# A change to a kernel

A Trainium2 kernel in Tile. Each change is traced through the code before it is run; then its result is given, and at the end why.

## The inputs

From the reference program:

~~~python
D_MODEL = 1024
BATCH = 1
SEQ = 2048
DEPTH = 1
ATT_HEADS = 16
ATT_KV_HEADS = 4
ATT_HEAD_DIM = 64
ATT_W = ATT_HEADS * ATT_HEAD_DIM
KV_W = ATT_KV_HEADS * ATT_HEAD_DIM
WINDOW = 128
BLOCK = 128
ROPE_THETA = 10000.0
SSD_HEADS = 8
SSD_HEAD_DIM = 64
SSD_W = SSD_HEADS * SSD_HEAD_DIM
SSD_GROUPS = 2
SSD_HPG = SSD_HEADS // SSD_GROUPS
SSD_STATE = 128
SSD_CONV = 5
CHUNK = 128
N_DIR = 2
XBC_W = SSD_W + 2 * SSD_GROUPS * SSD_STATE
MEM_LEN = 256
MEM_HEADS = 4
MEM_HEAD_DIM = 128
MEM_W = MEM_HEADS * MEM_HEAD_DIM
MIX_W = ATT_W + SSD_W + MEM_W
SPLIT_SIZES = (ATT_W, KV_W, KV_W, ATT_W, SSD_W, XBC_W, N_DIR * SSD_HEADS, MEM_W, MEM_W)
IN_W = ATT_W + 2 * KV_W + ATT_W + SSD_W + XBC_W + N_DIR * SSD_HEADS + 2 * MEM_W
EPS = 1e-6
kernel_name = "hymba_style_bidir_swa_ssd_memxattn_layer"
_drawn_inputs = setup_inputs
def setup_inputs(seed: int = 0) -> dict:
    key = jax.random.key(seed)
    ks = jax.random.split(key, 20)
    f32 = jnp.float32
    x = jax.random.normal(ks[0], (BATCH, SEQ, D_MODEL), f32)
    mem = jax.random.normal(ks[1], (BATCH, MEM_LEN, D_MODEL), f32)
    norm_mem_w = 1.0 + 0.02 * jax.random.normal(ks[2], (D_MODEL,), f32)
    norm_in_w = 1.0 + 0.02 * jax.random.normal(ks[3], (DEPTH, D_MODEL), f32)
    w_in = jax.random.normal(ks[4], (DEPTH, D_MODEL, IN_W), f32) * D_MODEL ** -0.5
    attn_sink = 0.5 * jax.random.normal(ks[5], (DEPTH, ATT_HEADS), f32)
    conv_w = jax.random.normal(ks[6], (DEPTH, SSD_CONV, XBC_W), f32) * SSD_CONV ** -0.5
    conv_b = 0.01 * jax.random.normal(ks[7], (DEPTH, XBC_W), f32)
    u = jax.random.uniform(ks[8], (DEPTH, N_DIR, SSD_HEADS), f32)
    dt0 = jnp.exp(u * (math.log(0.1) - math.log(0.001)) + math.log(0.001))
    dt_bias = dt0 + jnp.log(-jnp.expm1(-dt0))
    a_log = jnp.log(jax.random.uniform(ks[9], (DEPTH, N_DIR, SSD_HEADS), f32,
                                       minval=1.0, maxval=16.0))
    d_skip = 1.0 + 0.1 * jax.random.normal(ks[10], (DEPTH, SSD_HEADS), f32)
    ssd_norm_w = 1.0 + 0.02 * jax.random.normal(ks[11], (DEPTH, SSD_W), f32)
    w_mem_kv = jax.random.normal(ks[12], (DEPTH, D_MODEL, 2 * MEM_W), f32) * D_MODEL ** -0.5
    w_out = jax.random.normal(ks[13], (DEPTH, MIX_W, D_MODEL), f32) * MIX_W ** -0.5
    norm_out_w = 1.0 + 0.02 * jax.random.normal(ks[14], (D_MODEL,), f32)
    return {"x": x, "mem": mem, "norm_mem_w": norm_mem_w, "norm_in_w": norm_in_w,
            "w_in": w_in, "attn_sink": attn_sink, "conv_w": conv_w, "conv_b": conv_b,
            "dt_bias": dt_bias, "a_log": a_log, "d_skip": d_skip, "ssd_norm_w": ssd_norm_w,
            "w_mem_kv": w_mem_kv, "w_out": w_out, "norm_out_w": norm_out_w}
def setup_inputs(seed=0):
    import zlib
    import numpy as np
    out = dict(_drawn_inputs(seed))
    spreads = {}
    factors = {'norm_mem_w': 8.0,
     'norm_in_w': 4.575,
     'attn_sink': 8.0,
     'conv_b': 61.448,
     'd_skip': 28.024,
     'ssd_norm_w': 51.672,
     'norm_out_w': 8.258}
    for name, (base, spread) in spreads.items():
        noise = np.random.default_rng([zlib.crc32(name.encode()), seed]).standard_normal(out[name].shape)
        drawn = base * np.exp(spread * noise) if base else spread * noise
        out[name] = jnp.asarray(drawn.astype(out[name].dtype))
    for name, factor in factors.items():
        out[name] = (out[name] * factor).astype(out[name].dtype)
    return out
~~~

## The kernel

This version passes the check below. Parts that the changes do not touch are left out, as marked.

~~~python
from contextlib import ExitStack
import numpy as np
import concourse.bass as bass
import concourse.tile as tile
from concourse import mybir
from concourse.masks import make_identity
from concourse._compat import with_exitstack
F32 = mybir.dt.float32
F32R = mybir.dt.float32r
AF = mybir.ActivationFunctionType
ALU = mybir.AluOpType
PSUM = bass.MemoryType.PSUM
DRAM = bass.MemoryType.DRAM
P = 128
L = 2048
D = 1024
KT = D // P
NB = L // P
CH = 512
NPER = L // CH
NG = 4
NV = 272
MEM = 256
XW = CH + P
EPS = 1e-6
NEG = -1.0e30
WO1 = 9
WO_K = (0, 1, 2, 3, 12, 13, 14, 15, 8, 9, 10, 11, 4, 5, 6, 7)
T_K, T_XBC, T_Z, T_QM, T_GM = 16, 18, 26, 30, 34
def as32(ap):
    return ap.bitcast(F32)
def as32r(ap):
    return ap.bitcast(F32R)
@with_exitstack
def layer(ctx: ExitStack, tc: tile.TileContext, a: dict):
    nc = tc.nc
    def pool(name, bufs=1, space=None, stack=ctx, side="left"):
        kw = {} if space is None else {"space": space}
        return stack.enter_context(tc.tile_pool(name=name, bufs=bufs, side=side,
                                                reuse_waits="pool" if space == DRAM else "tile", **kw))
    const = pool("const")
    dram = pool("dram", space=DRAM)
# ... lines 43 to 46 left out
    sp = pool("sp")
    rx = ExitStack()
    st_ = pool("st_", stack=rx, side="right")
    wsp = pool("wsp", 3)
    wx = ExitStack()
    xhl = pool("xhl", 8, stack=wx)
    misc = pool("misc", 1, stack=wx)
    k_d = dram.tile([2, P, 2, L], F32, name="k_d")
    q_d = [dram.tile([2, P, 2, CH], F32, name=f"q_d{i}") for i in range(2)]
    xn_d = dram.tile([KT, P, L], F32, name="xn_d")
    xbc_d = dram.tile([8, P, L], F32, name="xbc_d")
    z_d = dram.tile([4, P, L], F32, name="z_d")
    y_d = dram.tile([4, P, L], F32, name="y_d")
    st_d = dram.tile([NB, 2, P, 512], F32, name="st_d")
    hb_d = dram.tile([NB, P, 512], F32, name="hb_d")
    f_d = dram.tile([NB * 16, P], F32, name="f_d")
    ef_d = dram.tile([NB * 16, P], F32, name="ef_d")
    mk_d = dram.tile([4, P, 2 * MEM], F32, name="mk_d")
    v_d = dram.tile([NB, P, 256], F32, name="v_d")
    mv_d = dram.tile([2, 2, P, 512], F32, name="mv_d")
    xr_d = dram.tile([NB, P, D], F32, name="xr_d")
    mix_d = dram.tile([16, P, L], F32, name="mix_d")
    turn = {"s": 0, "t": 0, "o": 0}
    until = {"s": [0.0] * 2, "t": [0.0] * 2, "o": [0.0]}
    def bank(pl, name):
        if name in turn:
            until[name][turn[name] % len(until[name])] = clock[0] + 3.0
            turn[name] += 1
        return pl.tile([P, 512], F32, name=name)
    def slot(name, n=1):
        while True:
            u = until[name]
            t = max(u[(turn[name] + i) % len(u)] for i in range(n))
            if t <= clock[0]:
                return
            yield max(t - clock[0], 0.1)
    def reads(name, us, back=1):
        u = until[name]
        u[(turn[name] - back) % len(u)] = clock[0] + us
    tc_order = ctx.enter_context(tc.manual_schedule(engines={mybir.EngineType.PE}))
    clock = [0.0]
    queues = {"att": [], "mem": [], "ssd": [], "inc": [], "fwd": []}
    limits = {"att": 3, "mem": 1, "ssd": 1, "inc": 1, "fwd": 1}
    active = {k: [] for k in queues}
    held = {"pm": 8, "pt": 3, "kst": 2}
    class Task:
        def __init__(self, gen):
            self.gen, self.ready, self.done = gen, 0.0, False
    def spawn(kind, gen):
        t = Task(gen)
        queues[kind].append(t)
        return t
    def advance(kind, t):
        try:
            t.ready = next(t.gen) + clock[0]
        except StopIteration:
            t.done = True
            active[kind].remove(t)
    def tick():
        for kind, q in queues.items():
            for t in list(active[kind]):
                if t.ready <= clock[0]:
                    advance(kind, t)
            while q and len(active[kind]) < limits[kind]:
                t = q.pop(0)
                active[kind].append(t)
                advance(kind, t)
    def idle(until):
        while clock[0] < until:
            tick()
            later = [t.ready for ts in active.values() for t in ts if t.ready > clock[0]]
            now = any(t.ready <= clock[0] for ts in active.values() for t in ts)
            if not now:
                clock[0] = min(later + [until])
    def need(*tasks):
        while not all(t.done for t in tasks):
            idle(clock[0] + 0.1)
    def main(gen):
        while True:
            try:
                next(gen)
            except StopIteration as e:
                return e.value
            tick()
    def take(what, n):
        while held[what] < n:
            yield 0.5
        held[what] -= n
    def mm(out, lhsT, rhs, start, stop):
        n = rhs.free_size()
        if rhs.dtype == F32R:
            clock[0] += 0.212 if n <= 160 else max(n, 256) * 0.000422
        else:
            clock[0] += max(n, 128) * 0.00167 * (0.5 if lhsT.free_size() <= 64 else 1.0)
        nc.tensor.matmul(out, lhsT=lhsT, rhs=rhs, start=start, stop=stop)
    def tr(out, in_):
        clock[0] += 0.11
        nc.tensor.transpose(out, in_, ident)
    def split3(out, pairs, start=True, stop=True):
        n = len(pairs)
        for i, (sh, sl, mh, ml) in enumerate(pairs):
            mm(out, sh, mh, start and i == 0, False)
            mm(out, sh, ml, False, False)
            mm(out, sl, mh, False, stop and i == n - 1)
            if i % 2:
                yield
    def split(hi, lo, x, eng=None):
        nc.scalar.copy(hi, x)
        (eng or nc.vector).tensor_tensor(lo, x, as32(hi), ALU.subtract)
    def load_w(src):
        n = src.shape[-1]
        with tc.high_priority(offset=400):
            ws = wsp.tile([P, D], F32, name="ws", bufs=2)
            nc.sync.dma_start(ws[:, :n], src)
            wh = wsp.tile([P, D], F32R, name="wh")
            wl = wsp.tile([P, D], F32R, name="wl")
            split(wh[:, :n], wl[:, :n], ws[:, :n])
        return wh, wl
    def proj(w, xs, o, n):
        ps = bank(ps_pj, "pj")
        yield from split3(ps[:, :n], [(w[0][:, k * P:(k + 1) * P], w[1][:, k * P:(k + 1) * P], xs[0][k][:, o:o + n],
                            xs[1][k][:, o:o + n]) for k in range(KT)])
        return ps[:, :n]
    def projs(parts, xs, n):
        pss = [bank(ps_pj, "pj") for _ in parts]
        for k in range(KT):
            for ps, (w, o) in zip(pss, parts):
                yield from split3(ps[:, :n], [(w[0][:, k * P:(k + 1) * P], w[1][:, k * P:(k + 1) * P],
                                               xs[0][k][:, o:o + n], xs[1][k][:, o:o + n])], k == 0, k == KT - 1)
            yield
        return [ps[:, :n] for ps in pss]
    def gate(ps, out):
        th = misc.tile([P, XW], F32, name="th", bufs=2)
        n = ps.shape[-1]
        nc.scalar.activation(th[:, :n], ps, AF.Tanh, scale=0.5)
        nc.vector.scalar_tensor_tensor(out, th[:, :n], 1.0, ps, ALU.add, ALU.mult)
    def rope(pa, pb, tab):
        n = tab.shape[-1]
        small = 2 * n <= XW
        def half(name):
            if small:
                return misc.tile([P, XW], F32, name="xp", bufs=4)[:, :2 * n].rearrange("p (j t) -> p j t", j=2)
            return misc.tile([P, 2, CH], F32, name=name)[:, :, :n]
# ... lines 190 to 192 left out
        nc.vector.tensor_tensor(t, t, u, ALU.add)
        hi = as32r(half("rt1"))
        split(hi, as32r(t), t)
        return hi, as32r(t)
    ident = const.tile([P, P], F32, name="ident")
    make_identity(nc, ident)
    ones = const.tile([P, P], F32, name="ones")
    nc.vector.memset(ones, 1.0)
    tri_le = const.tile([P, P], F32, name="tri_le")
    nc.gpsimd.affine_select(tri_le, ones, pattern=[[1, P]], compare_op=ALU.is_ge, fill=0.0,
                            base=0, channel_multiplier=-1)
    tri_ge = const.tile([P, P], F32, name="tri_ge")
    nc.gpsimd.affine_select(tri_ge, ones, pattern=[[-1, P]], compare_op=ALU.is_ge, fill=0.0,
                            base=0, channel_multiplier=1)
    band = const.tile([P, 3 * P], F32, name="band")
# ... lines 208 to 212 left out
    neghalf = const.tile([P, 8], F32, name="neghalf")
    nc.vector.memset(neghalf, -0.5)
    nw = const.tile([P, KT], F32, name="nw")
    nwm = const.tile([P, KT], F32, name="nwm")
    cw = const.tile([P, 8, 5], F32, name="cw")
    cb = const.tile([P, 8], F32, name="cb")
    dsk = const.tile([P, 4], F32, name="dsk")
    snw = const.tile([P, 4], F32, name="snw")
    sink = const.tile([P, 16], F32, name="sink")
    sink8 = const.tile([P, 16], F32, name="sink8")
    dtb = const.tile([P, 16], F32, name="dtb")
    aneg = const.tile([P, 16], F32, name="aneg")
    dcy = const.tile([P, NB, 2, 8], F32, name="dcy")
    head = const.tile([P, 8, 4], F32, name="head")
# ... lines 227 to 239 left out
    def rstd_cols(src, nblk):
        ss = misc.tile([P, 8], F32, name="ss", bufs=2)
        s2 = misc.tile([P, 2, 8], F32, name="s2")
        for b in range(nblk):
            for j in range(2):
                xn = misc.tile([P, XW], F32, name="cu", bufs=3)[:, :CH]
                nc.sync.dma_start(xn, src[b * P:(b + 1) * P, j * CH:(j + 1) * CH])
                nc.scalar.activation(xn, xn, AF.Square, accum_out=s2[:, j, b:b + 1])
        nc.vector.tensor_tensor(ss[:, :nblk], s2[:, 0, :nblk], s2[:, 1, :nblk], ALU.add)
        nc.vector.tensor_scalar(ss[:, :nblk], ss[:, :nblk], 1.0 / D, EPS, ALU.mult, ALU.add)
        nc.gpsimd.tensor_tensor(ss[:, :nblk], ss[:, :nblk], neghalf[:, :nblk], ALU.pow)
        return ss
    def diag(cols, n):
        dg = misc.tile([P, XW], F32, name="th", bufs=2)
        for b in range(n):
            nc.vector.tensor_scalar(dg[:, b * P:(b + 1) * P], ident, cols[:, b:b + 1], None, ALU.mult)
        return dg
    def rows_bc(dg, n, out):
        for b in range(0, n, 4):
            m = min(4, n - b) * P
            ps = bank(ps_s, "s")
            mm(ps[:, :m], ones, dg[:, b * P:b * P + m], True, True)
            nc.scalar.copy(out[:, b * P:b * P + m], ps[:, :m])
    def window(c):
        s = max(CH * c - P, 0)
        e = L if c == NPER - 1 else CH * (c + 1) - P
        return s, e
    def cols_x(c):
        s, _ = window(c)
        w = CH * (c + 1) - s
        return rstd_cols(a["x"][s:s + w, :], w // P)
    def diag_x(c, cols):
        return diag(cols, (CH * (c + 1) - window(c)[0]) // P)
    def rows_x(c, dg):
        w = CH * (c + 1) - window(c)[0]
        rb = misc.tile([P, XW], F32, name="cu", bufs=3)
        rows_bc(dg, w // P, rb)
        return rb
    def norm_x(c, rb):
        s, _ = window(c)
        w = CH * (c + 1) - s
        for kt in range(KT):
            x32 = misc.tile([P, XW], F32, name="xp", bufs=4)[:, :w]
            nc.sync.dma_start(x32, a["xT"][kt * P:(kt + 1) * P, s:s + w])
            nc.vector.scalar_tensor_tensor(x32, x32, nw[:, kt:kt + 1], rb[:, :w], ALU.mult, ALU.mult)
            nc.sync.dma_start(xn_d[kt, :, s:s + w], x32)
    def prep_x(c, rb=None, raw=None):
        s, _ = window(c)
        w = CH * (c + 1) - s
        hs, ls = [], []
        for kt in range(KT):
            x32 = misc.tile([P, XW], F32, name="xp", bufs=4)[:, :w]
            if raw is None:
                nc.sync.dma_start(x32, xn_d[kt, :, s:s + w])
            else:
                nc.vector.scalar_tensor_tensor(x32, raw[kt], nw[:, kt:kt + 1], rb[:, :w], ALU.mult, ALU.mult)
            xh = xhl.tile([P, XW], F32R, name="xh")
            xl = xhl.tile([P, XW], F32R, name="xl")
            split(xh[:, :w], xl[:, :w], x32)
            hs.append(xh)
            ls.append(xl)
        return hs, ls
    def tables(t0, n):
        tab = misc.tile([P, 3, CH], F32, name="tab")[:, :, :n]
        nc.sync.dma_start(tab, a["trig"][:, :, t0:t0 + n])
        return tab
    dts = {}
    def keys(c, xs):
        s, e = window(c)
        wa, wb = load_w(a["w_in"][T_K]), load_w(a["w_in"][T_K + 1])
        n = e - s if e - s <= CH else (e - s) // 2
        pas = yield from projs([(wa, o) for o in range(0, e - s, n)], xs, n)
        for o, pa in zip(range(0, e - s, n), pas):
            tab = tables(s + o, n)
            pb = yield from proj(wb, xs, o, n)
            for w, t in enumerate(rope(pa, pb, tab)):
                nc.sync.dma_start(k_d[w, :, :, s + o:s + o + n], as32(t))
    def values(c, xs):
        s, e = window(c)
# ... lines 319 to 322 left out
        raw = misc.tile([P, 5, 16], F32, name="dtraw")[:, :nb]
        for b in range(nb):
# ... lines 325 to 328 left out
            if b % 2 == 0:
                m = min(2, nb - b)
                v = misc.tile([P, XW], F32, name="cu", bufs=3)[:, :m * 256].rearrange("p (m d) -> p m d", m=m)
# ... lines 332 to 336 left out
    def steps(s, nb, raw):
        yield 1.0
        dt, fc, win = (sp.tile([P, 5, 2, 8], F32, name=nm, bufs=3)[:, :nb] for nm in ("dt", "fc", "win"))
        for b in range(nb):
            dts[s // P + b] = (dt[:, b], fc[:, b], win[:, b])
        q = misc.tile([P, 5, 16], F32, name="dq")[:, :nb]
# ... lines 343 to 380 left out
        fr = misc.tile([P, 2, 2 * P], F32, name="gm")[:, :, :P]
# ... lines 382 to 386 left out
    def conv(c, xs, i):
# ... lines 388 to 390 left out
        raw = misc.tile([P, XW + 6], F32, name="raw", bufs=2)
        n = w if w <= CH else w // 2
        for o in range(0, w, n):
            ps = yield from proj(wt, xs, o, n)
            nc.scalar.copy(raw[:, 2 + o:2 + o + n], ps)
        if e == L:
            nc.vector.memset(raw[:, 2 + w:4 + w], 0.0)
        else:
            nc.vector.tensor_copy(raw[:, 2 + w:6 + w], head[:, i])
        o0, o1 = (s + 2 if s else 0), min(e + 2, L)
        if s:
            nc.vector.tensor_copy(head[:, i], raw[:, 2:6])
        else:
            nc.vector.memset(raw[:, 0:2], 0.0)
        cnt, r0 = o1 - o0, o0 - s
        u = misc.tile([P, XW], F32, name="cu", bufs=3)[:, :cnt]
        th = misc.tile([P, XW], F32, name="th", bufs=2)[:, :cnt]
# ... lines 408 to 413 left out
    def z_gate(c, xs, i):
        w = load_w(a["w_in"][T_Z + i])
        zt = misc.tile([P, CH], F32, name="gm")
        ps = yield from proj(w, xs, CH * c - window(c)[0], CH)
        gate(ps, zt)
        nc.sync.dma_start(z_d[i, :, CH * c:CH * (c + 1)], zt)
    def heads(c, xs, g, tab):
# ... lines 421 to 424 left out
        qs = ap_.tile([P, 4, CH], F32R, name="qs", bufs=2)
        for w, t in enumerate(rope(pa, pb, tab)):
            nc.sync.dma_start(q_d[g % 2][w], as32(t))
            nc.sync.dma_start(as32(qs)[w * 64:(w + 1) * 64], q_d[g % 2][w].rearrange("(r p) j t -> (p j) r t", r=4))
        gt = ap_.tile([P, 2, CH], F32, name="gt", bufs=2)
        for u in range(2):
            ps = yield from proj(load_w(a["w_in"][4 * g + 2 + u]), xs, qo, CH)
            gate(ps, gt[:, u])
        kv = {}
        return [spawn("att", attention(c, g, i, qs, gt, kv)) for i in range(4 * c, 4 * c + 4)]
    def attention(c, g, i, qs, gt, kv):
        lo, hi = max(4 * c - 1, 0), min(4 * c + 4, NB - 1)
        k0, k1 = max(i - 1, 0), min(i + 1, NB - 1)
        nk = k1 - k0 + 1
        ks = slice((k0 - lo) * P, (k1 - lo + 1) * P)
        ms = slice((k0 - i + 1) * P, (k1 - i + 2) * P)
        w = nk * P
        tl = slice((i - 4 * c) * P, (i - 4 * c + 1) * P)
        if i == 4 * c:
            yield from take("kst", 1)
            kst = [ap_.tile([P, 6 * P], F32R, name=nm, bufs=2) for nm in ("khh", "kll")]
            for j in range(2):
                for u in range(2):
                    nc.sync.dma_start(as32(kst[j])[u * 64:(u + 1) * 64, :(hi + 1 - lo) * P],
                                      k_d[j, g * 32:(g + 1) * 32, :, lo * P:(hi + 1) * P].rearrange("p j t -> (p j) t"))
            vg = ap_.tile([P, 6, 64], F32, name="vg", bufs=2)
            nc.sync.dma_start(vg[:, :hi + 1 - lo], v_d[lo:hi + 1, :, g * 64:(g + 1) * 64].rearrange("b p d -> p b d"))
            yield 10.0
            kv["t"] = kst, vg
        yield from take("pm", 4)
        while "t" not in kv:
            yield 0.5
        kst, vg = kv["t"]
        pm = ap_.tile([P, 4, 3 * P + 4], F32, name="pm", bufs=2)
        mx = ap_.tile([P, 4], F32, name="mx", bufs=3)
        den = ap_.tile([P, 4], F32, name="den", bufs=3)
        nc.vector.tensor_copy(pm[:, :, w:w + 1], sink8[:, 4 * g:4 * g + 4].unsqueeze(2))
        for r in range(4):
            yield from slot("s")
            ss = bank(ps_s, "s")
            mm(ss[:, :w], qs[:, r, tl], kst[0][:, ks], True, False)
            mm(ss[:, :w], qs[:, r, tl], kst[1][:, ks], False, True)
            reads("s", 1.7)
            nc.vector.tensor_tensor_reduce(pm[:, r, :w], ss[:, :w], band[:, ms], 1.0,
# ... lines 469 to 478 left out
        for r in range(4):
            nc.scalar.activation(pm[:, r, :w], pm[:, r, :w], AF.Copy, scale=den[:, r:r + 1])
        yield 14.0 if c else 10.0
        yield from take("pt", nk)
        order = (1, 0, 2)[:nk]
        pts = [ap_.tile([P, 512], F32, name="pt", bufs=3) for _ in range(nk)]
        for n_, j in enumerate(order):
# ... lines 486 to 490 left out
            if n_ == 1:
                nc.vector.tensor_copy(pts[j], tt)
            else:
                nc.scalar.copy(pts[j], tt)
        yield 3.0
# ... lines 496 to 498 left out
        for j in order:
            vv = vg[:, k0 + j - lo]
            mm(oo[0:64, 0:256], vv, pts[j][:, 0:256], j == order[0], j == order[-1])
            mm(oo[64:128, 0:256], vv, pts[j][:, 256:512], j == order[0], j == order[-1])
        reads("o", 1.4)
        held["pt"] += nk
        ao = ap_.tile([P, 2, P], F32, name="ao", bufs=2)
        nc.vector.tensor_tensor(ao, oo[:, 0:256].rearrange("p (j t) -> p j t", j=2), gt[:, :, tl], ALU.mult)
        nc.sync.dma_start(mix_d[2 * g:2 * g + 2, :, i * P:(i + 1) * P].rearrange("j p t -> p j t"), ao)
    state = {}
    def carry(st, c, d):
        s = sp.tile([P, 512], F32, name="carry")
        nc.sync.dma_start(s, st_d[c, d])
        new = sp.tile([P, 512], F32, name="state", bufs=2)
        dec = dcy[:, c, d, :].unsqueeze(2).broadcast_to([P, 8, 64])
        nc.gpsimd.tensor_tensor(new.rearrange("p (r e) -> p r e", r=8), st.rearrange("p (r e) -> p r e", r=8),
                                dec, ALU.mult)
        nc.gpsimd.tensor_tensor(new, new, s, ALU.add)
        return new
    def ssd_load(c, g):
        dt, fc, win = dts[c]
        xc = sp.tile([P, 4, P], F32, name="xc", bufs=2)
        nc.sync.dma_start(xc, xbc_d[4 * g:4 * g + 4, :, c * P:(c + 1) * P].rearrange("j p t -> p j t"))
        fb = sp.tile([P, 2, 4, P], F32, name="fb", bufs=1)
        nc.sync.dma_start(fb, f_d[c * 16:(c + 1) * 16].rearrange("(d h) t -> d h t", d=2)[:, 4 * g:4 * g + 4, :]
                          .partition_broadcast(P))
        ee = sp.tile([P, 4, P], F32, name="b0")
# ... lines 526 to 531 left out
    def ssd_local(blocks):
# ... lines 533 to 535 left out
        for i, (c, g) in enumerate(parts):
            dt, fc, win = dts[c]
            if c == NB - 1 and g == 0:
                state["b"] = sp.tile([P, 512], F32, name="state", bufs=2)
# ... lines 540 to 546 left out
            nat = sp.tile([P, 3 * P], F32, name="nat", bufs=1)
# ... lines 548 to 552 left out
            cbm = sp.tile([P, 2, P], F32, name="cbm")
            nc.vector.tensor_tensor(cbm[:, 0], pc[:, :P], tri_le, ALU.mult)
            nc.vector.tensor_tensor(cbm[:, 1], pc[:, :P], tri_ge, ALU.mult)
            gg = sp.tile([P, 4, P], F32, name="b1")
# ... lines 557 to 561 left out
            xd = sp.tile([P, 2, 4, 64], F32, name="b2")
# ... lines 563 to 575 left out
            yo = sp.tile([P, 2, P], F32, name="yo")
# ... lines 577 to 584 left out
            so = sp.tile([P, 2, 256], F32, name="carry")
# ... lines 586 to 591 left out
    def mem_project(c, xs, hd):
# ... lines 593 to 596 left out
        qh = misc.tile([P, CH], F32R, name="qh")
        ql = misc.tile([P, CH], F32R, name="ql")
        nc.scalar.copy(qh, pq)
        nc.vector.tensor_tensor(ql, pq, as32(qh), ALU.subtract)
        gm = misc.tile([P, CH], F32, name="gmm")
        gate(pg, gm)
        mkt = misc.tile([P, 2 * MEM], F32R, name="mkt")
        nc.sync.dma_start(as32(mkt), mk_d[hd])
        mvt = misc.tile([P, 2, 2, P], F32R, name="mvt")
        nc.sync.dma_start(as32(mvt), mv_d[:, :, :, hd * P:(hd + 1) * P].rearrange("u m p d -> p u m d"))
        return spawn("mem", mem_attention(c, hd, qh, ql, gm, mkt, mvt))
    def mem_attention(c, hd, qh, ql, gm, mkt, mvt):
        yield 11.0
        pms = []
        for half in range(2):
# ... lines 612 to 618 left out
            mx = misc.tile([P, 2], F32, name="mmx", bufs=3)
            nc.vector.tensor_reduce(mx, ss.rearrange("p (j m) -> p j m", j=2), mybir.AxisListType.X, ALU.max)
            nc.vector.tensor_scalar(mx, mx, -(128.0 ** -0.5), None, ALU.mult)
            pm = misc.tile([P, 2, MEM], F32, name="mpm", bufs=2)
            den = misc.tile([P, 2], F32, name="mden", bufs=3)
# ... lines 624 to 629 left out
            pms.append(pm)
            yield 2.0 if half == 0 else 10.0
        yield from take("pt", 2)
        pts = []
        yield from slot("t", 2)
        for m in range(2):
# ... lines 636 to 639 left out
            hi = ap_.tile([P, 512], F32R, name="pt", bufs=3)
            nc.scalar.copy(hi, tt)
            pts.append((tt, hi))
        for m, (tt, hi) in enumerate(pts):
            lo = misc.tile([P, 512], F32R, name="mpm", bufs=2)
            nc.vector.tensor_tensor(lo, tt, as32(hi), ALU.subtract)
            pts[m] = tt, hi, lo
        yield 3.0
        yield from slot("o")
        oo = bank(ps_o, "o")
        for _ in split3(oo, [(mvt[:, 0, m], mvt[:, 1, m], pts[m][1], pts[m][2]) for m in range(2)]):
# ... lines 651 to 653 left out
        nc.vector.tensor_tensor(gm, oo, gm, ALU.mult)
        nc.sync.dma_start(mix_d[12 + hd, :, c * CH:(c + 1) * CH], gm)
    def incoming(c):
        if c == 0:
            state["f"] = sp.tile([P, 512], F32, name="state", bufs=2)
            nc.vector.memset(state["f"], 0.0)
        tl = slice(c * P, (c + 1) * P)
        cc = sp.tile([P, 2, P], F32, name="cbm")
        nc.sync.dma_start(cc, xbc_d.rearrange("(g j) p t -> p g j t", g=2)[:, :, 3, tl])
        hbt = sp.tile([P, 512], F32, name="b2")
        nc.sync.dma_start(hbt, hb_d[c])
        ef = sp.tile([P, 2, 4, P], F32, name="fb", bufs=1)
        ev = ef_d[c * 16:(c + 1) * 16].rearrange("(d q u) t -> u d q t", d=2, u=2)
        for u in range(2):
            nc.sync.dma_start(ef[u * 64:(u + 1) * 64], ev[u].partition_broadcast(64))
        yield 7.0
        for d, st_ in enumerate((state["f"], hbt)):
            yield from slot("s")
            py = bank(ps_s, "s")
            for pr in range(4):
                mm(py[:, pr * P:(pr + 1) * P], st_[:, pr * P:(pr + 1) * P], cc[:, pr // 2], True, True)
            reads("s", 1.6)
            nc.vector.tensor_tensor(ef[:, d], py.rearrange("p (q t) -> p q t", q=4), ef[:, d], ALU.mult)
            if d == 0:
                yield 0.6
        nc.gpsimd.tensor_tensor(ef[:, 0], ef[:, 0], ef[:, 1], ALU.add)
        if c < NB - 1:
            state["f"] = carry(state["f"], c, 0)
        inc[c] = ef
    inc = {}
    def forward(c):
        if c == 0:
            while not ssd_t.done:
                yield 1.0
            spawn("inc", incoming(0))
        tl = slice(c * P, (c + 1) * P)
        yy = sp.tile([P, 4, P], F32, name="b0")
        nc.sync.dma_start(yy, y_d[:, :, tl].rearrange("j p t -> p j t"))
        zz = sp.tile([P, 4, P], F32, name="b1")
        nc.sync.dma_start(zz, z_d[:, :, tl].rearrange("j p t -> p j t"))
        while c not in inc:
            yield 1.0
        nc.gpsimd.tensor_tensor(yy, yy, inc[c][:, 0], ALU.add)
        spawn("inc", incoming(c + 1)) if c < NB - 1 else None
        nc.gpsimd.tensor_tensor(yy, yy, zz, ALU.mult)
        nc.scalar.activation(zz, yy, AF.Square)
        zv = zz.rearrange("p (g j) t -> p g j t", g=2)
        nc.vector.tensor_tensor(zv[:, :, 0], zv[:, :, 0], zv[:, :, 1], ALU.add)
        yield 11.0
        yield from slot("t")
        pn = bank(ps_t, "t")
        for g in range(2):
            mm(pn[:, g:g + 1], zv[:, g, 0], ones[:, 0:1], True, True)
        reads("t", 1.0)
        rn = sp.tile([P, 2], F32, name="rn", bufs=2)
        nc.vector.tensor_scalar(rn, pn[:, :2], 1.0 / 256.0, 4.0 * EPS, ALU.mult, ALU.add)
        nc.gpsimd.tensor_tensor(rn, rn, neghalf[:, :2], ALU.pow)
        dg = sp.tile([P, 2, P], F32, name="yo")
        for g in range(2):
            nc.vector.tensor_scalar(dg[:, g], ident, rn[:, g:g + 1], None, ALU.mult)
        yield 5.5
        yield from slot("t")
        pn = bank(ps_t, "t")
        mm(pn[:, :2 * P], ones, dg.rearrange("p g t -> p (g t)"), True, True)
        reads("t", 2.0)
        for j in range(4):
            nc.vector.scalar_tensor_tensor(yy[:, j], yy[:, j], snw[:, j:j + 1], pn[:, (j // 2) * P:(j // 2 + 1) * P],
                                           ALU.mult, ALU.mult)
        nc.sync.dma_start(mix_d[8:12, :, tl].rearrange("j p t -> p j t"), yy)
    nc.sync.dma_start(nwm, a["nw_mem"])
    memh = st_.tile([P, KT, MEM], F32R, name="memh")
    meml = st_.tile([P, KT, MEM], F32R, name="meml")
    ms = [st_.tile([P, 4, MEM], F32, name="ms", bufs=2) for _ in range(2)]
    for k2 in range(2):
        nc.sync.dma_start(ms[k2], a["memT"][k2 * 512:(k2 + 1) * 512].rearrange("(j p) t -> p j t", p=P))
        if k2 == 0:
            wk = [load_w(a["w_mk"][0])]
    wv = load_w(a["w_mv"][0])
    nc.sync.dma_start(nw, a["nw_in"])
    x0 = window(NPER - 1)[0]
    xraw = [st_.tile([P, XW], F32, name="xraw", bufs=KT) for _ in range(KT)]
    with tc.high_priority(offset=0):
        for k in range(KT):
            nc.sync.dma_start(xraw[k], a["xT"][k * P:(k + 1) * P, x0:])
    msq = st_.tile([P, 4, MEM], F32, name="msq")
    for k2 in range(2):
        for j in range(4):
            k = 4 * k2 + j
            nc.scalar.activation(memh[:, k], ms[k2][:, j], AF.Copy, scale=nwm[:, k:k + 1])
            nc.vector.scalar_tensor_tensor(meml[:, k], ms[k2][:, j], nwm[:, k:k + 1], as32(memh)[:, k],
                                           ALU.mult, ALU.subtract)
    mh, ml = ([t[:, k] for k in range(KT)] for t in (memh, meml))
    mrow = misc.tile([P, MEM], F32, name="gm")
    vcol = const.tile([P, 2], F32, name="vcol")
    def rstd_sq(sq, nblk):
        pn = bank(ps_t, "t")
        for b in range(nblk):
            mm(pn[:, b:b + 1], sq[:, b * P:(b + 1) * P], ones[:, 0:1], True, True)
        ss = misc.tile([P, 8], F32, name="ss", bufs=2)
        with tc.high_priority(offset=300):
            nc.vector.tensor_scalar(ss[:, :nblk], pn[:, :nblk], 1.0 / D, EPS, ALU.mult, ALU.add)
            nc.gpsimd.tensor_tensor(ss[:, :nblk], ss[:, :nblk], neghalf[:, :nblk], ALU.pow)
        return ss
    def mem_keys(hd, w):
        ps = bank(ps_pj, "pj")
        yield from split3(ps[:, :MEM], [(w[0][:, k * P:(k + 1) * P], w[1][:, k * P:(k + 1) * P], mh[k], ml[k])
                                        for k in range(KT)])
        return ps[:, :MEM]
    def mem_keys_out(hd, ps):
        mk = st_.tile([P, 2 * MEM], F32R, name="mk", bufs=2)
        kf = st_.tile([P, MEM], F32, name="kf")
        nc.vector.tensor_tensor(kf, ps, mrow, ALU.mult)
        split(mk[:, :MEM], mk[:, MEM:], kf)
        nc.sync.dma_start(mk_d[hd], as32(mk))
    nc.scalar.activation(msq, ms[0], AF.Square)
    nc.scalar.activation(ms[1], ms[1], AF.Square)
    nc.vector.tensor_tensor(msq, msq, ms[1], ALU.add)
    for n in (2, 1):
        nc.vector.tensor_tensor(msq[:, :n], msq[:, :n], msq[:, n:2 * n], ALU.add)
    xsq = misc.tile([P, XW + 6], F32, name="raw", bufs=2)[:, :XW]
    for k in range(KT):
        sq = xsq if k == 0 else misc.tile([P, XW], F32, name="th", bufs=2)
        nc.scalar.activation(sq, xraw[k], AF.Square)
        if k:
            nc.vector.tensor_tensor(xsq, xsq, sq, ALU.add)
    pss = [bank(ps_pj, "pj") for _ in range(2)]
    def mem_values(k2, w=None):
        wh, wl = w or load_w(a["w_mv"][k2])
        for m in range(2):
            yield from split3(pss[m], [(mh[2 * k2 + j][:, m * P:(m + 1) * P], ml[2 * k2 + j][:, m * P:(m + 1) * P],
                                        wh[:, j * 512:(j + 1) * 512], wl[:, j * 512:(j + 1) * 512])
                                       for j in range(2)], start=k2 == 0, stop=k2 == 3)
    pk = main(mem_keys(0, wk[0]))
    main(mem_values(0, wv))
    mcol = rstd_sq(msq[:, 0], 2)
    nc.vector.tensor_scalar(vcol, mcol[:, :2], 0.5, None, ALU.mult)
    main(mem_values(1))
    rows_bc(diag(mcol, 2), 2, mrow)
    mem_keys_out(0, pk)
    xcol = rstd_sq(xsq, XW // P)
    main(mem_values(2))
    mem_keys_out(1, main(mem_keys(1, load_w(a["w_mk"][1]))))
    rb = st_.tile([P, XW], F32, name="rb")
    with tc.high_priority(offset=200):
        rows_bc(diag(xcol, XW // P), XW // P, rb)
        xs = prep_x(NPER - 1, rb, xraw)
    mem_keys_out(2, main(mem_keys(2, load_w(a["w_mk"][2]))))
    main(mem_values(3))
    mem_keys_out(3, main(mem_keys(3, load_w(a["w_mk"][3]))))
    small_constants()
    for m in range(2):
        mv = msq[:, 2 * m:2 * m + 2].rearrange("p j t -> p (j t)")
        mvs = [st_.tile([P, 512], F32R, name="mk", bufs=2) for _ in range(2)]
        nc.scalar.activation(mv, pss[m], AF.Copy, scale=vcol[:, m:m + 1])
        split(*mvs, mv, nc.gpsimd)
        for u in range(2):
            nc.sync.dma_start(mv_d[u, m], as32(mvs[u]))
    main(keys(NPER - 1, xs))
    main(values(NPER - 1, xs))
    rx.close()
    ap_ = pool("ap_", stack=rx, side="right")
    att = {}
    mem_t = None
    fwd = []
    for c in range(NPER - 1, -1, -1):
        if c < NPER - 1:
            main(keys(c, xs))
            main(values(c, xs))
        tab = tables(CH * c, CH)
        for g in range(NG):
            if c and g == 1:
                cols = cols_x(c - 1)
            if c and g == 2:
                dg = diag_x(c - 1, cols)
            if g >= 2:
                need(*att[c, g - 2])
            elif c < NPER - 1:
                need(*att[c + 1, g + 2])
            if c == 0:
                need(mem_t)
                mem_t = main(mem_project(c, xs, g))
            att[c, g] = main(heads(c, xs, g, tab))
            if c and g == 2:
                norm_x(c - 1, rows_x(c - 1, dg))
            for i in range(2 * g, 2 * g + 2) if c else ((0, 1, 2, 3, 4), (5, 6, 7), (), ())[g]:
                main(conv(c, xs, i))
                if i == 7:
                    ssd_t = spawn("ssd", ssd_local(range(4 * c + 3, 4 * c - 1, -1)))
            for i in (g,) if c else ((), (0,), (1,), (2, 3))[g]:
                main(z_gate(c, xs, i))
            if c:
                if mem_t is not None:
                    need(mem_t)
                mem_t = main(mem_project(c, xs, g))
        if c == 0:
            fwd = [spawn("fwd", forward(b)) for b in range(NB)]
        if c:
            with tc.high_priority(offset=200):
                xs = prep_x(c - 1)
    need(mem_t)
    woh, wol = {}, {}
    for k in WO_K[:3]:
        woh[k], wol[k] = load_w(a["w_out"][k * P:(k + 1) * P, :])
    wx.close()
    fp = pool("fp")
    wo = pool("wo")
    def load_wo(pl, k):
        ws = wsp.tile([P, D], F32, name="ws", bufs=2) if k % 2 else fp.tile([P, D], F32, name="xr", bufs=2)
        nc.sync.dma_start(ws, a["w_out"][k * P:(k + 1) * P, :])
        wol[k] = pl.tile([P, D], F32R, name=f"wol{k}")
        woh[k] = pl.tile([P, D], F32R, name=f"woh{k}")
        split(woh[k], wol[k], ws, nc.vector)
    for k in WO_K[3:WO1]:
        load_wo(wo, k)
    nwo = fp.tile([P, D], F32, name="nwo")
    nc.sync.dma_start(nwo, a["nw_out"].partition_broadcast(P))
    def rest_wo():
        rx.close()
        wo2 = pool("wo2", side="right")
        for k in WO_K[WO1:]:
            load_wo(wo2, k)
    def mixed(c, qs):
        mh, ml = {}, {}
        for q in qs:
            lo = fp.tile([P, 4, P], F32R, name="mxl", bufs=6)
            nc.sync.dma_start(as32(lo), mix_d[4 * q:4 * q + 4, :, c * P:(c + 1) * P].rearrange("j p t -> p j t"))
            hi = fp.tile([P, 4, P], F32R, name="mxh", bufs=5)
            split(hi, lo, as32(lo))
            for j in range(4):
                mh[4 * q + j], ml[4 * q + j] = hi[:, j], lo[:, j]
        return mh, ml
    def products(pf, mh, ml, order, first, last):
        for j, (n_, k) in enumerate(order):
            cs = slice(n_ * 512, (n_ + 1) * 512)
            yield from split3(pf[n_], [(mh[k], ml[k], woh[k][:, cs], wol[k][:, cs])], k == first, k == last)
            if j % 2:
                yield
            if k == last:
                yield n_
    def early(c):
        pf = [bank(ps_pj, "pj") for _ in range(2)]
        mh, ml = mixed(c, (0, 3))
        xr = fp.tile([P, D], F32, name="xr", bufs=2)
        nc.sync.dma_start(xr, a["x"][c * P:(c + 1) * P, :])
        order = [(n_, k) for k in mh for n_ in range(2)]
        if begun:
            order.sort(key=lambda v: v[0])
        for n_ in products(pf, mh, ml, order, WO_K[0], WO_K[7]):
            if n_ is not None:
                cs = slice(n_ * 512, (n_ + 1) * 512)
                nc.vector.tensor_tensor(xr[:, cs], pf[n_], xr[:, cs], ALU.add)
            yield
        nc.sync.dma_start(xr_d[c], xr)
        begun.add(c)
    begun = set()
    def out_block(c):
        tl = slice(c * P, (c + 1) * P)
        pf = [bank(ps_pj, "pj") for _ in range(2)]
        for qs in (((2, 1),) if c in begun else ((0, 3), (2, 1))):
            if qs[0]:
                need(fwd[c])
            mh, ml = mixed(c, qs)
            if qs[0] == 0 or c in begun:
                xr = fp.tile([P, D], F32, name="xr", bufs=2)
                nc.sync.dma_start(xr, xr_d[c] if c in begun else a["x"][tl, :])
            order = [(n_, k) for k in mh for n_ in range(2)]
            if c:
                order.sort(key=lambda v: v[0])
            for n_ in products(pf, mh, ml, order, WO_K[8] if c in begun else WO_K[0], WO_K[-1]):
                if n_ is not None:
                    cs = slice(n_ * 512, (n_ + 1) * 512)
                    nc.vector.tensor_tensor(xr[:, cs], pf[n_], xr[:, cs], ALU.add)
                yield
        sq = fp.tile([P, 512], mybir.dt.bfloat16, name="sq")
        s2 = fp.tile([P, 2], F32, name="s2", bufs=2)
        rs = fp.tile([P, 1], F32, name="rs", bufs=2)
        for n_ in range(2):
            cs = slice(n_ * 512, (n_ + 1) * 512)
            nc.scalar.activation(sq, xr[:, cs], AF.Square, accum_out=s2[:, n_:n_ + 1])
        nc.vector.tensor_tensor(rs, s2[:, 0:1], s2[:, 1:2], ALU.add)
        nc.vector.tensor_scalar(rs, rs, 1.0 / D, EPS, ALU.mult, ALU.add)
        nc.gpsimd.tensor_tensor(rs, rs, neghalf[:, :1], ALU.pow)
        for n_ in range(2):
            cs = slice(n_ * 512, (n_ + 1) * 512)
            nc.vector.scalar_tensor_tensor(xr[:, cs], xr[:, cs], rs, nwo[:, cs], ALU.mult, ALU.mult)
            nc.sync.dma_start(a["out"][tl, cs], xr[:, cs])
    last = NB - 1
    while not all(t.done for ts in att.values() for t in ts):
        if last < 4:
            need(*[t for ts in att.values() for t in ts])
        else:
            main(early(last))
            last -= 1
    rest_wo()
    while last > 3 and not fwd[1].done:
        main(early(last))
        last -= 1
    for c in range(NB):
        main(out_block(c))
def _columns():
    r32, r64, r128 = np.arange(32), np.arange(64), np.arange(128)
    tiles = []
    for g in range(4):
        for o in (0, 32):
            tiles.append(np.concatenate([(4 * g + r) * 64 + o + r32 for r in range(4)]))
        for j in range(2):
            tiles.append(1536 + np.concatenate([(4 * g + j) * 64 + r64, (4 * g + j + 2) * 64 + r64]))
    for o in (0, 32):
        tiles.append(1024 + np.concatenate([g * 64 + o + r32 for g in range(4)]))
    for n in (0, 1, 4, 6, 2, 3, 5, 7):
        tiles.append(3072 + n * 128 + r128)
    for base in (2560, 4112, 4624):
        for n in range(4):
            tiles.append(base + n * 128 + r128)
    return tiles
def prepare(x, mem, norm_mem_w, norm_in_w, w_in, attn_sink, conv_w, conv_b, dt_bias, a_log, d_skip, ssd_norm_w,
            w_mem_kv, w_out, norm_out_w):
    f = lambda v: np.ascontiguousarray(np.asarray(v))
    x0, mem0, wi, wm, wo = (np.asarray(v)[0] for v in (x, mem, w_in, w_mem_kv, w_out))
    tiles = _columns()
    ktp = lambda w: w.reshape(-1, P, w.shape[-1]).transpose(1, 0, 2)
    rows = np.concatenate([4 * g * 64 + np.concatenate([(j * 64) + np.arange(64), (j + 2) * 64 + np.arange(64)])
                           for g in range(4) for j in range(2)] + [np.arange(1024, 2048)])
    vc = np.concatenate([np.arange(1280, 1536), np.arange(4096, 4112)])
    xo = np.concatenate([n * 128 + np.arange(128) for n in (0, 1, 4, 6, 2, 3, 5, 7)])
    pos = np.arange(L, dtype=np.float32)
    inv = np.float32(1.0) / (np.float32(10000.0) ** (np.arange(0, 64, 2, dtype=np.float32) / np.float32(64)))
    ang = (pos[:, None] * inv[None, :]).astype(np.float32)
    tbl = lambda fn: f(np.tile(fn(ang.astype(np.float64)).astype(np.float32).T, (4, 1)))
    return {
        "xT": f(x0.T), "x": f(x0), "memT": f(mem0.T), "mem": f(mem0),
        "w_in": f(np.stack([ktp(wi[:, c]).reshape(P, KT * P) for c in tiles])),
        "w_v": f(ktp(wi[:, vc]).reshape(P, KT * NV)),
        "w_mk": f(np.stack([ktp(wm[:, n * P:(n + 1) * P]).reshape(P, KT * P) for n in range(4)])),
        "w_mv": f(ktp(wm[:, 512:]).reshape(P, 4, 1024).transpose(1, 0, 2)),
        "w_out": f(wo[rows]),
        "nw_in": f(np.asarray(norm_in_w)[0].reshape(KT, P).T),
        "nw_mem": f(np.asarray(norm_mem_w).reshape(KT, P).T),
        "nw_out": f(norm_out_w),
        "sink": f(np.asarray(attn_sink)[0]),
        "conv_w": f(np.asarray(conv_w)[0][:, xo].T.reshape(8, P, 5).transpose(1, 0, 2)),
        "conv_b": f(np.asarray(conv_b)[0][xo].reshape(8, P).T),
        "dt_bias": f(np.asarray(dt_bias)[0].reshape(16)),
        "a_log": f(np.asarray(a_log)[0].reshape(16)),
        "d_skip": f(np.repeat(np.asarray(d_skip)[0], 64).reshape(4, P).T),
        "ssd_norm": f(np.asarray(ssd_norm_w)[0].reshape(4, P).T),
        "trig": f(np.stack([-tbl(np.sin), tbl(np.cos), tbl(np.sin)], 1)),
    }
def kernel(**inputs):
    import concourse.bacc as _bacc
    from concourse.bass_utils import run_bass_kernel_spmd as _run
    arrays = prepare(**inputs)
    nc = _bacc.Bacc("TRN2", target_bir_lowering=False, num_devices=1, dynamic_dma_scratch_size=1024)
    args, feed = {}, {}
    for name, arr in arrays.items():
        feed[f"in_{name}_dram"] = arr
        args[name] = nc.dram_tensor(f"in_{name}_dram", arr.shape, mybir.dt.from_np(arr.dtype), kind="ExternalInput").ap()
    args["out"] = nc.dram_tensor("out_0_dram", (L, D), F32, kind="ExternalOutput").ap()
    with tile.TileContext(nc, schedule_with_timeline_sim=True) as tc:
        layer(tc, args)
    r = _run(nc, [feed], core_ids=[0])
    return r.results[0]["out_0_dram"].reshape(1, L, D)
~~~

## The check

Each version is built for the chip and then run in the instruction-level simulator with its race detector on. The run must end, and the outputs must be finite and agree with the reference within bounds. A version can fail by a data race, a semaphore race, a deadlock, NaN or inf, wrong values, a read of memory that it has not written, or a refusal by the build. The simulator fills memory that was never written with NaN and refuses most reads of bytes that still belong to an earlier tile. Tile gives a tile its slot at its first write; tiles of one tag take their slots in the order in which the code first writes them, while other ready work may be reordered; a deadlock over slots is found when the kernel is built.

## Change 1, to the kernel above

~~~diff
--- before.py
+++ after.py
@@ -851,14 +851,26 @@
             with tc.high_priority(offset=200):
                 xs = prep_x(c - 1)
     need(mem_t)
+    def mixed_tiles(c, qs, los, his):
+        mh, ml = {}, {}
+        for q, lo, hi in zip(qs, los, his):
+            nc.sync.dma_start(as32(lo), mix_d[4 * q:4 * q + 4, :, c * P:(c + 1) * P].rearrange("j p t -> p j t"))
+            split(hi, lo, as32(lo))
+            for j in range(4):
+                mh[4 * q + j], ml[4 * q + j] = hi[:, j], lo[:, j]
+        return mh, ml
+    first = [wsp.tile([P, D], F32R, name="ws", bufs=2).rearrange("p (u j t) -> p u j t", u=2, j=4) for _ in range(2)]
+    first = mixed_tiles(NB - 1, (0, 3), *([t[:, 0], t[:, 1]] for t in first))
     woh, wol = {}, {}
     for k in WO_K[:3]:
         woh[k], wol[k] = load_w(a["w_out"][k * P:(k + 1) * P, :])
+    idle(clock[0] + 3.0)
     wx.close()
     fp = pool("fp")
     wo = pool("wo")
     def load_wo(pl, k):
-        ws = wsp.tile([P, D], F32, name="ws", bufs=2) if k % 2 else fp.tile([P, D], F32, name="xr", bufs=2)
+        ws = (wsp.tile([P, D], F32, name="ws", bufs=2) if k % 2 and pl is not wo else
+              fp.tile([P, D], F32, name="nwo") if k == 13 else fp.tile([P, D], F32, name="xr", bufs=2))
         nc.sync.dma_start(ws, a["w_out"][k * P:(k + 1) * P, :])
         wol[k] = pl.tile([P, D], F32R, name=f"wol{k}")
         woh[k] = pl.tile([P, D], F32R, name=f"woh{k}")
@@ -873,15 +885,8 @@
         for k in WO_K[WO1:]:
             load_wo(wo2, k)
     def mixed(c, qs):
-        mh, ml = {}, {}
-        for q in qs:
-            lo = fp.tile([P, 4, P], F32R, name="mxl", bufs=6)
-            nc.sync.dma_start(as32(lo), mix_d[4 * q:4 * q + 4, :, c * P:(c + 1) * P].rearrange("j p t -> p j t"))
-            hi = fp.tile([P, 4, P], F32R, name="mxh", bufs=5)
-            split(hi, lo, as32(lo))
-            for j in range(4):
-                mh[4 * q + j], ml[4 * q + j] = hi[:, j], lo[:, j]
-        return mh, ml
+        los, his = ([fp.tile([P, 4, P], F32R, name=nm, bufs=n) for _ in qs] for nm, n in (("mxl", 6), ("mxh", 5)))
+        return mixed_tiles(c, qs, los, his)
     def products(pf, mh, ml, order, first, last):
         for j, (n_, k) in enumerate(order):
             cs = slice(n_ * 512, (n_ + 1) * 512)
@@ -892,7 +897,7 @@
                 yield n_
     def early(c):
         pf = [bank(ps_pj, "pj") for _ in range(2)]
-        mh, ml = mixed(c, (0, 3))
+        mh, ml = mixed(c, (0, 3)) if begun else first
         xr = fp.tile([P, D], F32, name="xr", bufs=2)
         nc.sync.dma_start(xr, a["x"][c * P:(c + 1) * P, :])
         order = [(n_, k) for k in mh for n_ in range(2)]
~~~

### Trace

1. The diff, hunk by hunk.
   - `mixed_tiles(c, qs, los, his)` is a new function: the old body of `mixed`, with the tiles passed in.
   - `first` is two F32R tiles `[P, 1024]` from `wsp`, name "ws", `bufs=2`, viewed as `(u j t)` = 2×4×128. They are filled for block 15 with q = 0 and 3, ahead of `load_w` for `WO_K[:3]`.
   - `idle(clock[0] + 3.0)` is added before `wx.close()`.
   - `load_wo` changes its staging tile: "ws" only for odd k outside `wo`, "nwo" for k = 13, otherwise "xr".
   - `mixed` allocates lists of "mxl" and "mxh" tiles and calls `mixed_tiles`.
   - `early` uses `first` while `begun` is empty.

2. Shapes and operands of `first`. A tile has 1024 F32R elements per partition, 4 KiB, the same as the other "ws" tiles, so the tag does not grow. `t[:, 0]` is lo and `t[:, 1]` is hi, each `[P, 4, 128]`. The DMA fills `as32(lo)`, `nc.scalar.copy(hi, x)` writes hi, and the subtraction rewrites lo in place, as the old code did. All of it is SBUF on DMA, ScalarE and VectorE. `zip(qs, los, his)` needs two lists of two. The call unpacks `*([t[:, 0], t[:, 1]] for t in first)`, which passes two lists: los = [first0 u0, first0 u1] and his = [first1 u0, first1 u1].

3. That corrects the reading in step 2. q = 0 pairs lo = first0[:, 0] with hi = first1[:, 0]; q = 3 pairs lo = first0[:, 1] with hi = first1[:, 1]. So first0 holds both lows and first1 both highs. Every half is distinct and written before it is read, and `mh`/`ml` name the same halves, so the values are right. It does mean that the matmuls of every k in {0..3, 12..15} read both tiles.

4. Are the source bytes of `mix_d` ready? Rows 0..3 of block 15 come from `attention` of c = 3, g = 0 and 1, and rows 12..15 from `mem_attention` of c = 3. Both were traced long before: `need(*att[3, 0])` and `need(*att[3, 1])` came at g = 2 and 3 of c = 3, and `need(mem_t)` covers the mem tasks. Tile orders the DRAM write before the read. This one closes.

5. Slots of tag "ws". `wsp` has "ws" with `bufs=2`. `load_w` takes one "ws" per call, released once its `split` has read it. At the tail the order of first writes in the code is:
   - first0, first1: the last `load_w` tiles before them (`z_gate(0, xs, 3)`) drain through `split`, so both slots are granted. Now 2 of 2 are held.
   - `load_w` for k = 0: `ws = wsp.tile([P, D], F32, name="ws", bufs=2)`, first written by `nc.sync.dma_start(ws[:, :n], src)`. It needs a slot that first0 or first1 has given up.
   - k = 1 and k = 2 likewise.

6. When does either of first0, first1 give up its slot? A release depends on all accessors. The last accessors are the matmuls of `early(15)`, where `mh, ml = mixed(c, (0, 3)) if begun else first`. In `order` the first pair is (0, 0), since `begun` is empty and no sort happens: (0,0), (1,0), (0,1), (1,1), ... (1,15). The first matmul is `mm(out, sh, mh, ...)` with sh = mh[0] in first1 and mh = `woh[0][:, 0:512]`.

7. Who writes `woh[0]`? `load_w(a["w_out"][0:128, :])`, through `split(wh[:, :n], wl[:, :n], ws[:, :n])`, which reads the third "ws" tile of step 5. The chain:
   - the DMA into ws for k = 0 waits for the release of first0 or first1;
   - that release waits for all matmuls of `early(15)` that read it;
   - the first of these waits for `woh[0]`;
   - `woh[0]` waits for the DMA into ws for k = 0.
   It is a closed cycle. All 16 products read both tiles, so neither can leave early.

8. Could something open the cycle? Three ways are tested.
   - Reordering: `load_w` sits in `tc.high_priority(offset=400)`, but tiles of one tag are first written in code order, so its ws cannot overtake `first`. Priority does not help.
   - Separate tags: the pool (`wsp`), the name "ws" and bufs 2 are the same, and names act as shared tags throughout ("cu", "th", "pt" are shared between functions this way). The F32R dtype does not make another tag.
   - `early(15)` never traced, which would leave `first` with no matmul reader and release it after its split: the loop `while not all(t.done ...)` calls `main(early(last))` with last = 15. `att[0, 3]` was spawned at g = 3 of c = 0. Its leader yields 10.0 after loading keys, then each task yields 10.0 and 3.0 more, with only three active and `att[0, 2]` queued ahead. Between its spawn and the loop lie two `z_gate` calls of 24 matmuls at 0.216, about 10.4 µs of clock, plus the idle of 3.0 and whatever `need(mem_t)` takes. The `mem_t` of c = 0, g = 3 was spawned earlier than `att[0, 3]`, so it adds little. Eight tasks in threes cannot end in that. Were they done, `while last > 3 and not fwd[1].done` still calls `early(15)`: fwd has limit 1, and `forward(0)` and `forward(1)` yield at least 16.5 each after `ssd_t`. The reader is there.

9. PE order adds a second tie. PE runs under `manual_schedule`, so its matmuls stay in traced order, and the products for k = 12..15 stand behind those for k = 0. Even a per-tile view gives no way round.

10. The other places. `load_wo(wo, k)` runs for 3, 12, 13, 14, 15, 8. With `pl is not wo` false, none takes "ws"; 3, 12, 14, 15, 8 use "xr" (2 slots, each freed by its split) and 13 uses "nwo" (one slot), after which the real `nwo` takes it once the split has read it. `rest_wo` uses "ws" for 9, 11, 5 and 7, after `early(15)` has been traced, so those add no cycle. `mixed` requests both lo tiles and then both hi tiles; slots come at first write, so the sequence is as before.

11. `idle(clock[0] + 3.0)` only advances tasks while `misc` is still open, and attention tasks use `ap_`, open until `rest_wo`. The forward and incoming tasks use `sp`, also open. No stale pool is touched.

12. Weighing. The dataflow of `first` gives right values and its bytes are all written. The slot cycle of steps 5 to 7 holds on every schedule and is met while the kernel is built, before any simulated run. No other fault was found that could come earlier. The forecast is a deadlock over the two "ws" slots.

Verdict before the run: it deadlocks (chance of passing: 4 in 100).

### Result

The version deadlocked.

~~~text
DeadlockException: Deadlock detected!
Tile ws_14045 (needed by I-14046, InstDMACopy from kernel.py::160) is waiting for a slot of tag 'ws' (without tag= or offset=, a tile's tag is its name) of pool 'wsp' (bufs=2); all of that tag's slots are held by ws_14037, ws_14038.
Tile state_14763 (needed by I-14764, InstTensorTensor from kernel.py::514) is waiting for a slot of tag 'state' (without tag= or offset=, a tile's tag is its name) of pool 'sp' (bufs=2); all of that tag's slots are held by state_14242, state_14634.
Tile xc_14269 (needed by I-14270, InstDMACopy from kernel.py::521) is waiting for a slot of tag 'xc' (without tag= or offset=, a tile's tag is its name) of pool 'sp' (bufs=2); all of that tag's slots are held by xc_13766, xc_14019.
Tile mxl_14787 (needed by I-14791, InstDMACopy from kernel.py::857) is waiting for a slot of tag 'mxl' (without tag= or offset=, a tile's tag is its name) of pool 'fp' (bufs=6); all of that tag's slots are held by mxl_14306, mxl_14307, mxl_14507, mxl_14508, mxl_14693, mxl_14694.
Tile pm_14294 (needed by I-14297, InstTensorCopy from kernel.py::461) is waiting for a slot of tag 'pm' (without tag= or offset=, a tile's tag is its name) of pool 'ap_' (bufs=2); all of that tag's slots are held by pm_13939, pm_14085.
Tile fb_14640 (needed by I-14641, InstDMACopy from kernel.py::668) is waiting for a slot of tag 'fb' (without tag= or offset=, a tile's tag is its name) of pool 'sp' (bufs=1); all of that tag's slots are held by fb_14271.
Tile b0_14273 (needed by I-14274, InstActivation from kernel.py::528) is waiting for a slot of tag 'b0' (without tag= or offset=, a tile's tag is its name) of pool 'sp' (bufs=1); all of that tag's slots are held by b0_14023.
Tile mxh_14696 (needed by I-14701, InstTensorCopy from kernel.py::154) is waiting for a slot of tag 'mxh' (without tag= or offset=, a tile's tag is its name) of pool 'fp' (bufs=5); all of that tag's slots are held by mxh_14308, mxh_14309, mxh_14509, mxh_14510, mxh_14695.
[cut]
~~~

## Trying a fix

Steps 5 to 7 found it: ws_14037 and ws_14038 are the two `first` tiles, and ws_14045 is the staging tile of `load_w` for `WO_K[0]`. Taking `first` after the three loads frees those loads from `early(15)`. The message is cut.

~~~diff
--- before.py
+++ after.py
@@ -860,9 +860,9 @@
                 mh[4 * q + j], ml[4 * q + j] = hi[:, j], lo[:, j]
         return mh, ml
-    first = [wsp.tile([P, D], F32R, name="ws", bufs=2).rearrange("p (u j t) -> p u j t", u=2, j=4) for _ in range(2)]
-    first = mixed_tiles(NB - 1, (0, 3), *([t[:, 0], t[:, 1]] for t in first))
     woh, wol = {}, {}
     for k in WO_K[:3]:
         woh[k], wol[k] = load_w(a["w_out"][k * P:(k + 1) * P, :])
+    first = [wsp.tile([P, D], F32R, name="ws", bufs=2).rearrange("p (u j t) -> p u j t", u=2, j=4) for _ in range(2)]
+    first = mixed_tiles(NB - 1, (0, 3), *([t[:, 0], t[:, 1]] for t in first))
     idle(clock[0] + 3.0)
     wx.close()
~~~

The three weight loads now release "ws" after their splits, and only then does `first` take both slots. `load_wo(wo, k)` never asks for "ws", so the weights of `early(15)` do not wait for it. The "ws" requests of `rest_wo` can wait for those matmuls without a cycle. No tag grows. The remaining risk is a second fault, such as an order over "xr" or "nwo", that the deadlock hid; it looks small. Chance of passing: 90 in 100.

The patched version passed the check.

The run confirms that the three loads are built once `first` comes after them; it was not run on a chip. The patch cures the slot cycle and keeps the early fetch of block 15, its staging in "ws" and the new `load_wo` staging. It gives up the start of that fetch ahead of the three loads. No run tested the "nwo" staging alone.

## Why change 1 failed

A tag's slots are granted in code order and each returns only after its tile's last reader, so the tiles that fill all of a tag's slots must not all keep them until readers that need a later tile of the tag. The message gives tag and count; the order is Tile's rule. Before the change each "ws" tile was read by its own `split` alone, and `mixed` used "mxl" and "mxh" from `fp`.

The lines on the other tags are likely the pile-up behind the PE, whose order is fixed by `manual_schedule`.

On a chip. The build stops while the instructions are being ordered, so no program exists and nothing reaches a chip.

The trace in hindsight. The forecast was right, and by the real cause. Steps 5 to 7 decided it, and they hold. The recounts agree: 16 products, 24 matmuls per `z_gate` and about 10.4 in all, k = 0, 1, 2 for the loads, and 9, 11, 5, 7 for "ws" in `rest_wo`.

Step 2 says that `t[:, 0]` is lo and `t[:, 1]` is hi, while the unpacked call makes the first tile both lows and the second both highs. Step 3 corrects it, and the forecast does not rest on it.

Step 8's claim that `att[0, 3]` is unfinished when the loop starts rests on estimated clock values and on `attention`, partly left out; its fallback, `early(15)` in the second loop, does not need it. The message settles the doubt over whether the F32R tiles share the tag. The passing run of the patched version shows that, with the `mixed_tiles` pairing and the "nwo" staging in place, the check accepts the values.

To carry over. When a prefetch borrows slots of a staging tag, find every reader of the borrowed tiles and every operand that these readers wait for. If each borrowed tile has a reader that waits for an operand loaded through the same tag later in the code, and the borrowed tiles fill all its slots, the build deadlocks.
